# A change to a kernel

A Trainium2 kernel in Tile. Each change is traced through the code before it is run; then its result is given, and at the end why.

## The inputs

From the reference program:

~~~python
D_MODEL = 2048
BATCH = 1
SEQ = 256
DEPTH = 1
CONV_WIDTH = D_MODEL // 2
DW_CONV_SIZE = 31
SG_WIDTH = D_MODEL // 2
SG_CHUNK = 128
SG_GROUPS = 8
SG_GROUP_DIM = SG_WIDTH // SG_GROUPS
N_HEADS = D_MODEL // 128
N_KV_GROUPS = 4
HEADS_PER_GROUP = N_HEADS // N_KV_GROUPS
HEAD_DIM = D_MODEL // 32
CMP_BLOCK = 32
CMP_STRIDE = 16
CMP_HIDDEN = 4 * HEAD_DIM
SLC_BLOCK = 64
SLC_TOP_N = 16
WINDOW = 512
NSA_Q_BLOCK = 64
D_FF = 5632
FFN_CONV_SIZE = 3
A_IN = 2 * CONV_WIDTH
B_IN = 2 * SG_WIDTH
Q_IN = N_HEADS * HEAD_DIM
KV_IN = 6 * N_KV_GROUPS * HEAD_DIM
NSA_GATE_IN = 3 * N_HEADS
MERGE_IN = 3 * D_MODEL
N_IN = A_IN + B_IN + Q_IN + KV_IN + NSA_GATE_IN + MERGE_IN
EPS = 1e-6
NEG = -1e30
FORCE = 1e4
kernel_name = "hybrid_conformer_gmlp_nsa_block"
~~~

The reference program's inputs, by name, type and shape:

~~~text
x: float32 [1, 256, 2048]
norm_mix_pre: float32 [1, 2048]
norm_mix_post: float32 [1, 2048]
norm_ffn_pre: float32 [1, 2048]
norm_ffn_post: float32 [1, 2048]
w_in: float32 [1, 2048, 12848]
conv_a_w: float32 [1, 31, 1024]
conv_a_b: float32 [1, 1024]
ln_a_g: float32 [1, 1024]
ln_a_b: float32 [1, 1024]
w_a_out: float32 [1, 1024, 2048]
ln_b_g: float32 [1, 1024]
ln_b_b: float32 [1, 1024]
sg_w: float32 [1, 8, 128, 128]
sg_b: float32 [1, 8, 128]
w_b_out: float32 [1, 1024, 2048]
cmp_pe_k: float32 [1, 32, 64]
cmp_w1_k: float32 [1, 32, 64, 256]
cmp_w2_k: float32 [1, 256, 64]
cmp_pe_v: float32 [1, 32, 64]
cmp_w1_v: float32 [1, 32, 64, 256]
cmp_w2_v: float32 [1, 256, 64]
w_c_out: float32 [1, 1024, 2048]
w_o: float32 [1, 2048, 2048]
w_up: float32 [1, 2048, 11264]
ffn_conv_w: float32 [1, 3, 11264]
ffn_conv_b: float32 [1, 11264]
w_down: float32 [1, 5632, 2048]
~~~

## The kernel

This version passes the check below. Parts that the changes do not touch are left out, as marked.

~~~python
from collections import deque
from contextlib import ExitStack
import concourse.bass as bass
import concourse.tile as tile
from concourse import mybir
from concourse._compat import with_exitstack
F32 = mybir.dt.float32
R = mybir.dt.float32r
AF = mybir.ActivationFunctionType
ALU = mybir.AluOpType
AX = mybir.AxisListType
PSUM = bass.MemoryType.PSUM
D = 2048
T = 256
KT = 16
FF = 5632
NFT = FF // 128
EPS = 1e-6
EARLY = [(0, 1), (2, 3), (4, 5), (6, 7), (8, 9), (11, 12), (13, 14), (15, 16), (17, 18), (19, 20)]
LATE = []
PLAIN = [*range(22, 33), 10, 21, *range(33, NFT)]
PAIRS = EARLY + LATE
FIRST = "PPPYPPQPPYPPPQPPYPPQPPYPPQPPYPPQPP"
SECOND = "PPPRRRRWPYWPPQWPWPYGPPQPPYPPQKPYKPQKPYKBPQKK"
MADE = [(p, j) for p, steps in enumerate((FIRST, SECOND)) for j, c in enumerate(c for c in steps if c in "QY") if c == "Y"]
BA, BB, BC, BG = 2100, 2200, 2200, 2500
PR = 1000
WARM = [512] * 12 + [128] * 2
S1, S2, S3 = 6, 12, 14
TINY = 1e-30
NEG = -1e30
C_NMP, C_NFP, C_CW, C_CB, C_LG, C_LB, C_PK, C_PV, C_FW, C_FB = 0, 16, 32, 280, 288, 296, 304, 320, 336, 600
N_FP = 688
K_MK, K_CA, K_C1, K_BM, K_KM, K_RJ, K_ID, K_END = 0, 256, 288, 320, 448, 512, 516, 644
@with_exitstack
def block(ctx: ExitStack, tc: tile.TileContext, x, xf, fp, cst, rows, sgw, w1, w2, wf_a, wt_bv, wf_bu, wf_c,
          wt_vs, wf_q, wt_g, wt_p, wt_o, wf_up, wt_dn, wt_dq, out):
    nc = tc.nc
    V, S, PE, G = nc.vector, nc.scalar, nc.tensor, nc.gpsimd
    PZ = ctx.enter_context(tc.tile_pool(name="pz", bufs=1))
    P0 = ctx.enter_context(tc.tile_pool(name="p0", bufs=1))
    PH_ctx = ExitStack()
    PH = PH_ctx.enter_context(tc.tile_pool(name="ph", bufs=1, side="right"))
    PS = ctx.enter_context(tc.tile_pool(name="ps", bufs=4, space=PSUM))
    marks = set()
    PB = {}
    def banks(single, double):
        if PB:
            PB["ctx"].close()
        PB["ctx"] = ctx.enter_context(ExitStack())
        PB["pool"] = PB["ctx"].enter_context(tc.tile_pool(name=f"pb{single}{len(marks)}", bufs=single, space=PSUM))
        PB["double"] = double
    def bank(shape, name):
        return PB["pool"].tile(shape, F32, tag="bg", name=name)
    def two_banks(shape, name):
        return PB["pool"].tile(shape, F32, tag="bg2", bufs=PB["double"], name=name)
    def row(i0, n):
        return bass.AP(tensor=rows.tensor, offset=rows.offset + i0, ap=[[0, 128], [1, n]])
    bg = deque()
    debt = [0.0]
    def pump(ns):
        debt[0] = min(debt[0], 0.0) + ns if not bg else debt[0] + ns
        while bg and debt[0] > 0:
            try:
                debt[0] -= next(bg[0])
            except StopIteration:
                bg.popleft()
    uid = [0]
    behind = []
    def fetch(src, n):
        uid[0] += 1
        raw = P0.tile([128, 1024], F32, tag="wraw", bufs=5, name=f"wraw{uid[0]}")
        fetched[0] = nc.sync.dma_start(raw[:, :n], src).ins
        return raw
    fetched = [None]
    def rests(name):
        return P0.tile([128, 1152], R, tag="wlo", bufs=4, name=name)
    def spread(k):
        return k % 8 * 128 + (0, 16, 20)[(k > 0) + (k == KT - 1)]
    def split2(raw):
        hi = P0.tile([128, 1024], R, tag="whi", bufs=4, name="s" + raw.name)
        lo = rests("r" + raw.name)[:, 0:1024]
        for c in (slice(0, 512), slice(512, 1024)):
            with chained():
                a = S.activation(hi[:, c], raw[:, c], AF.Copy)
                v = V.tensor_sub(lo[:, c], raw[:, c], hi[:, c].bitcast(F32))
            chain[:] = [a.ins, v.ins]
        return hi, lo
    chain = []
    def chained():
        order = ExitStack()
        for ins in chain:
            order.enter_context(tc.issue_after(ins))
        return order
    def piece(src, n, into=None, first=None):
        raw = fetch(src, n)
        if into:
            hl = into.pop(0)
            hi, lo = hl[:, 0], hl[:, 1]
        else:
            hi = P0.tile([128, 1024], R, tag="whi", bufs=4, name=f"whi{uid[0]}")
            lo = rests(f"wlo{uid[0]}")
        with ExitStack() as order:
            if behind:
                for ins in behind.pop(0):
                    order.enter_context(tc.issue_after(ins))
            else:
                order.enter_context(tc.high_priority(offset=int(PR)))
            S.activation(hi[:, :n], raw[:, :n], AF.Copy)
            if first is None:
                V.tensor_sub(lo[:, :n], raw[:, :n], hi[:, :n].bitcast(F32))
            else:
                apart(lo, raw, hi, first)
        return hi, lo
    def apart(lo, raw, hi, first, do=None):
        for a, b, to in ((0, 128, 0), (128, 1024, 144)) if first else ((0, 896, 16), (896, 1024, 916)):
            x = (lo[:, to:to + b - a], raw[:, a:b], hi[:, a:b].bitcast(F32))
            if do:
                do(V, V.tensor_sub, *x)
            else:
                V.tensor_sub(*x)
    def granule(src, feat=False):
        return [piece(src[:, a:a + 1024], 1024, first=not a if feat else None) for a in (0, 1024)]
    def ftile(src, mov):
        hs = granule(src, True)
        ps = PS.tile([128, 2, T], F32, tag="acc", name=f"ps{uid[0]}")
        mm_f(ps, hs, mov)
        return ps
    def mm_f(ps, ws, mov):
        for run in lumps(ps, ws, mov):
            run()
    def lumps(ps, ws, mov, t=None):
        ts = slice(0, T) if t is None else slice(t * 128, t * 128 + 128)
        n = 8 * len(ws)
        m = 8 if n > 8 else 7
        def h(ks):
            for k in ks:
                c = (k % 8) * 128
                ins = PE.matmul(ps[:, :, ts], lhsT=ws[k // 8][0][:, c:c + 128], rhs=mov[:, k, :, ts],
                                start=(k == 0 and not t), stop=(k == n - 1), skip_group_check=t is not None).ins
            return ins
        def l(ks):
            for k in ks:
                c = spread(k)
                ins = PE.matmul(ps[:, 1, ts], lhsT=ws[k // 8][1][:, c:c + 128], rhs=mov[:, k, 0, ts], start=False,
                                stop=False, skip_group_check=True).ins
            return ins
        return [lambda: h(range(m)), lambda: l(range(n)), lambda: h(range(m, n))]
    pe_last = [None]
    def in_line(work, *args):
        with tc.issue_after(pe_last[0]):
            pe_last[0] = work(*args)
    def mm_t(ps, xh, xl, hi, lo, first, last):
        PE.matmul(ps, lhsT=xh, rhs=hi, start=first, stop=False)
        PE.matmul(ps, lhsT=xh, rhs=lo, start=False, stop=False)
        return PE.matmul(ps, lhsT=xl, rhs=hi, start=False, stop=last).ins
    def until(name):
        while name not in marks:
            try:
                debt[0] -= next(bg[0])
            except StopIteration:
                bg.popleft()
    def mark(name):
        marks.add(name)
        yield 0
    T1 = {}
    def fsum(ps, dst, scale=1.0, rb=None):
        t1 = T1["pool"].tile([128, T], F32, tag="q", bufs=T1["bufs"], name=f"t1_{uid[0]}")
        with tc.high_priority(offset=int(PR)):
            S.activation(t1, ps[:, 1], AF.Copy)
            V.tensor_add(t1 if rb is not None else dst, ps[:, 0], t1)
            if rb is not None:
                V.scalar_tensor_tensor(dst, t1, scale, rb, op0=ALU.mult, op1=ALU.mult)
    act_last = [None]
    def rsqrt(pool, var, n, nm):
        if n == T:
            y, t = q1("rsy" + nm), q1("rst" + nm)
        else:
            y = pool.tile([128, n], F32, tag=f"rs_y{n}", bufs=2, name="rsy" + nm)
            t = pool.tile([128, n], F32, tag=f"rs_t{n}", bufs=2, name="rst" + nm)
        act_last[0] = S.activation(y, var, AF.Sqrt).ins
        V.reciprocal(y, y)
        V.tensor_mul(t, y, y)
        V.scalar_tensor_tensor(t, t, -0.5, var, op0=ALU.mult, op1=ALU.mult)
        V.scalar_tensor_tensor(y, t, 1.5, y, op0=ALU.add, op1=ALU.mult)
        return y
    fps = PZ.tile([128, N_FP], F32, name="fps")
    idn = PH.tile([128, 128], F32, name="idn")
    P1c = ExitStack()
    P1 = P1c.enter_context(tc.tile_pool(name="p1", bufs=1))
    T1["pool"], T1["bufs"] = P1, 12
    def q1(name, shape=(128, T)):
        return P1.tile(list(shape), F32, tag="q", bufs=12, name=name)
    def s16(pool, shape, dt, name):
        return pool.tile(shape, dt, tag="s16", bufs=1 if pool is P0 else 3, name=name)
    def s8(shape, dt, name):
        return P1.tile(shape, dt, tag="s8", bufs=4, name=name)
    xt = s16(P1, [128, KT, T], F32, "xt")
    raws = []
    def xin(a, b, queue=nc.sync):
        with ExitStack() as after:
            if a >= 4:
                after.enter_context(tc.issue_after(fetched[0]))
            fetched[0] = queue.dma_start(xt[:, a:b], xf[:, a:b]).ins
    xin(0, 1, S)
    S.dma_start(fps[:, 0:C_CW], fp[:, 0:C_CW])
    xin(1, 2, S)
    raws.append(fetch(wt_bv[0, :, 0:512], 512))
    nc.sync.dma_start(raws[0][:, 512:], wt_bv[0, :, 512:])
    raws.append(fetch(wt_bv[1], 1024))
    for k in range(2, 5):
        if k % 2 == 0:
            xin(k, k + 2)
        raws.append(fetch(wt_bv[k], 1024))
    warm = PZ.tile([128, 1], F32, name="warm")
    G.memset(warm, 1.0)
# ... lines 217 to 219 left out
    wz = P1.tile([128, 512], mybir.dt.bfloat16, tag="q", bufs=12, name="wz")
    G.memset(wz, 1.0)
    wp0 = PS.tile([128, 512], F32, tag="acc", name="warm0")
    for n in WARM:
        PE.matmul(wp0[:, 0:n], lhsT=wz[:, 0:128], rhs=wz[:, 0:n], start=True, stop=True)
    cs = P1.tile([128, K_END - 128], F32, name="cs")
    ones = P1.tile([128, 128], F32, name="ones")
    G.memset(ones, 1.0 / 1024)
    def diag(r, nm):
        dg = q1(f"dg{nm}", (128, 128)) if nm[0] == "h" else small(f"dg{nm}", (128, 128))
        return dg, V.tensor_scalar(dg, ident, r, None, op0=ALU.mult).ins
    def norm1(parts, nm, n=1):
        v = PZ.tile([128, n], F32, tag=f"ssv{n}", bufs=4, name="ssv" + nm)
        V.reduce_sum(v, parts, axis=AX.X)
        variance[0] = V.tensor_scalar(v, v, 1.0 / D, EPS, op0=ALU.mult, op1=ALU.add).ins
        return rsqrt(PZ, v, n, nm)
    variance = [None]
    junk = P0.tile([128, 512], mybir.dt.bfloat16, name="junk")
    hT = PH.tile([128, KT, 2, T], R, tag="hT", name="hT")
    PH.tile([128, 120], F32, name="fill")
    def enter(k):
        w = fps[:, C_NMP + k:C_NMP + k + 1]
        with chained():
            a = S.activation(hT[:, k, 0], xt[:, k], AF.Copy, scale=w)
            v = V.scalar_tensor_tensor(hT[:, k, 1], xt[:, k], w, hT[:, k, 0].bitcast(F32), op0=ALU.mult,
                                       op1=ALU.subtract)
        chain[:] = [a.ins, v.ins]
    sq = s8([128, 4, T], F32, "sq")
    def square(k):
        i = k % 3 + 1 if k else 0
        with chained():
            a = S.activation(sq[:, i], xt[:, k], AF.Square)
            if k:
                v = V.tensor_add(sq[:, 0], sq[:, 0], sq[:, i])
                chain[:] = [a.ins, v.ins]
# ... lines 255 to 257 left out
    rh = P1.tile([128, 2], F32, name="rh")
# ... lines 259 to 263 left out
    def tables(i):
        if i == 0:
            nc.sync.dma_start(fps[:, C_CW:], fp[:, C_CW:])
            G.tensor_scalar(fps[:, C_CW:C_CB], fps[:, C_CW:C_CB], 0.5, None, op0=ALU.mult)
        elif i == 1:
            nc.sync.dma_start(cs, cst[:, 0:K_END - 128])
        elif i == 2:
            nc.sync.dma_start(rgb.rearrange("p a n -> p (a n)"), row(4096, 2048))
        elif i == 4:
            nc.sync.dma_start(rsg[:, 0], sgw)
            for g in range(8):
                G.affine_select(rsg[:, 0, g], rsg[:, 0, g], pattern=[[1, 128]], compare_op=ALU.is_ge, fill=0.0,
                                base=0, channel_multiplier=-1)
        elif i == 5:
            nc.sync.dma_start(rsg[:, 1].rearrange("p g t -> p (g t)"), row(6144, 1024))
    def rms_sum():
        ssp = bank([128, 2], "ssp")
        for t in range(2):
            in_line(lambda: PE.matmul(ssp[:, t:t + 1], lhsT=sq[:, 0, t * 128:t * 128 + 128], rhs=ones[:, 0:1],
                                      start=True, stop=True).ins)
        with tc.high_priority(offset=int(PR)):
            v = PZ.tile([128, 2], F32, tag="ssv2", bufs=4, name="ssvx")
            V.tensor_scalar(v, ssp, 1024.0 / D, EPS, op0=ALU.mult, op1=ALU.add)
            r0 = rsqrt(PZ, v, 2, "x")
            V.tensor_scalar(rh, r0, 0.5, None, op0=ALU.mult)
            return r0, [diag(r0[:, t:t + 1], f"h{t}")[0] for t in range(2)]
    def rms_all(dgs):
        rbp = bank([128, T], "rbp")
        for t in range(2):
            in_line(lambda: PE.matmul(rbp[:, t * 128:t * 128 + 128], lhsT=ones, rhs=dgs[t], start=True, stop=True).ins)
        with tc.high_priority(offset=int(PR)):
            S.activation(rb, rbp, AF.Copy, scale=1024.0)
    parts = []
    for k in range(2):
        enter(k)
        parts.append(split2(raws[k]))
    pv = {(cb, t): PS.tile([128, 512], F32, tag="acc", name=f"pv{cb}_{t}") for cb in range(2) for t in range(2)}
    tss = [slice(t * 128, t * 128 + 128) for t in range(2)]
    for k in range(KT):
        for j, cb in ((k, 0), (k, 1)) if k < 14 else ((14, 0), (15, 0)) if k == 15 else ():
            hi, lo = parts[j]
            c = slice(cb * 512, cb * 512 + 512)
            if k:
                for t in range(2):
                    ops = (pv[cb, t], hT[:, j, 0, tss[t]], hT[:, j, 1, tss[t]], hi[:, c], lo[:, c], False, j == KT - 1)
                    if k < 13:
                        mm_t(*ops)
                    elif (k, cb, t) == (13, 0, 0):
                        pe_last[0] = mm_t(*ops)
                    else:
# ... lines 314 to 322 left out
        if n < KT:
            if n >= 5:
                if n in (6, 8, 10):
                    xin(*{6: (6, 8), 8: (8, 12), 10: (12, 16)}[n])
                raws.append(fetch(wt_bv[n], 1024))
            enter(n)
            parts.append(split2(raws[n]))
            with tc.issue_after(fetched[0]):
                if n == 5:
                    nc.sync.dma_start(idn, cst[:, K_ID:K_ID + 128])
                elif n >= 9:
                    tables(n - 9)
        if k >= 4:
# ... lines 336 to 340 left out
    def gelus(cb):
        for t in range(2):
            with tc.high_priority(offset=int(PR)):
                S.activation(vb[:, t, cb * 512:cb * 512 + 512], pv[cb, t], AF.Gelu, scale=r0[:, t:t + 1])
# ... lines 345 to 352 left out
    def lnb_gen():
        mv = P1.tile([128, 2, 2], F32, name="mv")
        st = P1.tile([128, 2, 2, 6], F32, name="bst")
# ... lines 356 to 360 left out
        var = P1.tile([128, 2], F32, name="bvar")
# ... lines 362 to 364 left out
        for t in range(2):
            V.tensor_scalar(vb[:, t], vb[:, t], mv[:, t, 0:1], r[:, t:t + 1], op0=ALU.subtract, op1=ALU.mult)
            yield 600
            for c in range(2):
# ... lines 369 to 373 left out
                yield 600
    bg.append(lnb_gen())
    bg.append(mark("vb"))
    G.memset(hb[:, :, 0:30], 0.0)
    At = s16(P1, [128, 8, 2, T], R, "At")
    def conv_gen(i):
        js = (2 * i, 2 * i + 1)
        def w(j, k):
            return fps[:, C_CW + j * 31 + k:C_CW + j * 31 + k + 1]
        for j in js:
            S.activation(ca[:, j], hb[:, j, 30:286], AF.Identity, bias=fps[:, C_CB + j:C_CB + j + 1],
                         scale=w(j, 30))
        for k in range(30):
            for j in js:
                V.scalar_tensor_tensor(ca[:, j], hb[:, j, k:k + T], w(j, k), ca[:, j], op0=ALU.mult,
                                       op1=ALU.add)
                yield 400
    def lna_gen():
        def total(acc, nm):
            ps = bank([128, T], "lnp" + nm)
            PE.matmul(ps, lhsT=ones, rhs=acc, start=True, stop=True)
            return ps
# ... lines 396 to 431 left out
    BUDGET = BA
    for j in range(8):
# ... lines 434 to 442 left out
        if j % 2:
            bg.append(conv_gen(j // 2))
        pump(BUDGET)
    bg.append(lna_gen())
    bg.append(mark("A"))
    BUDGET = BB
    ub = s8([128, 8, T], F32, "ub")
    Bt_box = {}
    def sg_gen(gi):
        ps = bank([128, 2, 128], f"psg{gi}")
        for t in range(2):
            PE.matmul(ps[:, t], lhsT=vb[:, t, gi * 128:gi * 128 + 128], rhs=rsg[:, 0, gi], start=True, stop=True)
        f = q1(f"sgf{gi}", (128, 2, 128))
        V.tensor_add(f, ps, rsg[:, 1, gi][:, None, :].to_broadcast([128, 2, 128]))
        u = ub[:, gi]
        V.tensor_mul(u, u, f.rearrange("p a t -> p (a t)"))
        yield 740
        Bt = Bt_box["t"]
        S.activation(Bt[:, gi, 0], u, AF.Copy)
        V.tensor_sub(Bt[:, gi, 1], u, Bt[:, gi, 0].bitcast(F32))
        yield 350
    Bt_box["t"] = s16(P1, [128, 8, 2, T], R, "Bt")
# ... lines 465 to 475 left out
    BUDGET = BC
# ... lines 477 to 481 left out
    kcb = P1.tile([128, 2, 32], F32, name="kcb")
    vbd = P1.tile([128, 2, 4, 128], F32, name="vbd")
# ... lines 484 to 490 left out
    def cmp_prep(kv):
# ... lines 492 to 494 left out
        for c in range(4):
            tmp = q1(f"bt{kv}{c}", (128, 4, 4, 16))
            G.memset(tmp[:, :, :, 15], 0.0)
            for i in range(4):
                jj = 4 * c + i
                V.tensor_scalar(tmp[:, i, :, 0:15], kd_t[:, kv, :, 2 * jj:2 * jj + 225:16], pe[:, jj:jj + 1], None,
                                op0=ALU.add)
                yield 150
            tf = tmp.rearrange("p i g n -> p i (g n)")
            S.activation(bk[:, 4 * c:4 * c + 4, 0], tf, AF.Copy)
            V.tensor_sub(bk[:, 4 * c:4 * c + 4, 1], tf, bk[:, 4 * c:4 * c + 4, 0].bitcast(F32))
            yield 350
    def cmp_gen(kv):
# ... lines 508 to 528 left out
        hid = P1.tile([128, 2, 64], F32, tag="hid", bufs=2, name=f"hid{kv}")
        for h in range(2):
            th = P1.tile([128, 64], F32, tag="hth", bufs=2, name=f"hth{kv}{h}")
# ... lines 532 to 556 left out
    sel = P1.tile([128, 64], F32, name="sel")
    with tc.issue_after(fetched[0]):
        V.tensor_add(sel, idn[:, 0:64], idn[:, 64:128])
    for kv in range(2):
        bg.append(cmp_prep(kv))
        bg.append(cmp_gen(kv))
    kkv = s8([128, 2, 1024], F32, "kkv")
    kk = kkv[:, 0].rearrange("p (g b t) -> p g b t", g=2, b=2)
# ... lines 565 to 569 left out
    gsg = P1.tile([128, 2, 48], F32, name="gsg")
    pvs = [[PS.tile([128, 304 if b == 0 else 256], F32, tag="acc", name=f"pvs{t}{b}") for b in range(2)]
           for t in range(2)]
    for b, (w, each, a0) in enumerate(((304, 3, 0), (256, 4, KT * 304))):
        for k0 in range(0, KT, each):
            ks = range(k0, min(k0 + each, KT))
            hi, lo = piece(wt_vs[:, a0 + k0 * w:a0 + (ks[-1] + 1) * w], len(ks) * w)
            for i, k in enumerate(ks):
                c = slice(i * w, i * w + w)
                for t in range(2):
                    ts = slice(t * 128, t * 128 + 128)
                    mm_t(pvs[t][b], hT[:, k, 0, ts], hT[:, k, 1, ts], hi[:, c], lo[:, c], k == 0, k == KT - 1)
            pump(BUDGET * len(ks) * w / 2240)
        for t in range(2):
            with tc.high_priority(offset=int(PR)):
# ... lines 585 to 588 left out
    V.tensor_scalar(gsgf, gsgf, 1.0, 0.5, op0=ALU.add, op1=ALU.mult)
# ... lines 590 to 595 left out
    def cmp_attn(qt):
# ... lines 597 to 603 left out
        m = P1.tile([128, 16], F32, tag="cm", name=f"cm{qt}")
        def bc(a):
            return a[:, None, :].to_broadcast([128, 16, 16])
        def bi(a):
            return a[:, :, None].to_broadcast([128, 16, 16])
        V.tensor_add(e, psf, bc(cs[:, K_CA + qt * 16:K_CA + qt * 16 + 16]))
        V.reduce_max(m, e, axis=AX.X)
# ... lines 611 to 615 left out
        V.reduce_sum(m, e, axis=AX.X)
        V.tensor_scalar(m, m, TINY, None, op0=ALU.max)
# ... lines 618 to 629 left out
    def in_turns(work):
        last = None
        for out, lhsT, rhs, start, stop in work:
            with ExitStack() as order:
                if last is not None:
                    order.enter_context(tc.issue_after(last))
                last = PE.matmul(out, lhsT=lhsT, rhs=rhs, start=start, stop=stop, skip_group_check=True).ins
    half = [slice(0, 64), slice(64, 128)]
    class Unit:
        def __init__(self, qt, gg, br):
            self.at = qt, gg, br
            self.nm = f"{qt}{gg}{br}"
        def scores(self):
# ... lines 643 to 649 left out
            m = self.m = P1.tile([128, 2, 8], F32, tag="am", bufs=2, name="am" + self.nm)
# ... lines 651 to 707 left out
    def attn():
        units = [Unit(qt, gg, br) for qt in range(2) for gg in range(2) for br in range(2)]
        yield from units[0].scores()
        for n, u in enumerate(units):
            if n + 1 < len(units):
                yield from units[n + 1].scores()
            yield from u.weights()
            if u.at[2] == 0:
                O = bank([128, 4, 128], "O" + u.nm)
            yield from u.values(O)
    for qt in range(2):
        bg.append(cmp_attn(qt))
    def alloc_C():
        Ct_box["t"] = s16(P1, [128, 8, 2, T], R, "Ct")
        Ct_box["ep"] = s16(P1, [128, 2, 2, 4, T], F32, "ep")
        banks(2, 1)
        yield 0
    def single():
        banks(4, 0)
        yield 0
    bg.append(alloc_C())
    bg.append(attn())
    bg.append(single())
    bg.append(mark("C"))
    BUDGET = BG
    mac = s16(P0, [128, 2, D], F32, "mac")
    mix = {}
    made = tc.dram_tile([max(len(MADE), 1), 128, 2560], F32, name="made")
    def weight_sums(quads, room):
        for n in quads:
            p, j = MADE[n]
            y = room(n)
            L, U = slice(0, 512), slice(512, 1024)
# ... lines 741 to 759 left out
    MIXER = min(len(MADE), 8)
    making, now = weight_sums(range(MIXER), lambda n: P1.tile([128, 2560], F32, tag="wsum", name=f"wsum{n}")), [None]
    def branch(bi, act_of):
        for cb in range(4):
            pg = [PS.tile([128, 512], F32, tag="acc", name=f"pg{bi}{cb}{t}") for t in range(2)]
# ... lines 765 to 786 left out
            py = [PS.tile([128, 512], F32, tag="acc", name=f"py{bi}{cb}{t}") for t in range(2)]
# ... lines 788 to 816 left out
            if bi == 2:
                bg.append(mix_gen(cb))
            pump(BUDGET)
    def mix_gen(cb):
        for k in range(4 * cb, 4 * cb + 4):
            pt = bank([128, T], f"pm{k}")
            for t in range(2):
                PE.transpose(pt[:, t * 128:t * 128 + 128], mac[:, t, k * 128:k * 128 + 128], ident)
            S.activation(mix["h"][:, k], pt, AF.Copy, scale=0.5)
            V.scalar_tensor_tensor(mix["l"][:, k], pt, 0.5, mix["h"][:, k].bitcast(F32), op0=ALU.mult,
                                   op1=ALU.subtract)
            yield 500
    branch(0, lambda: Bt_box["t"])
    branch(1, lambda: At)
    until("A")
    branch(2, lambda: Ct_box["t"])
    for _ in making:
        pass
# ... lines 835 to 841 left out
    ss1 = [PZ.tile([128, 4], F32, tag="ss4", bufs=3, name=f"ss1{t}") for t in range(2)]
    ss2 = PZ.tile([128, 2, 8], F32, tag="ss8", name="ss2")[:, :, 0:4]
    po = {}
    def wo(cb, p):
        return wt_o[cb * 4 + p // 2][:, (p % 2) * 1024:(p % 2) * 1024 + 1024]
    def mm_o(cb, t, p, hl, halves=(0, 1)):
        if p == 0 and 0 in halves:
            po[cb, t] = PS.tile([128, 512], F32, tag="acc", name=f"po{cb}_{t}")
        ts = slice(t * 128, t * 128 + 128)
        for i in halves:
            k = 2 * p + i
            last = mm_t(po[cb, t], mh[:, k, ts], ml[:, k, ts], hl[0][:, i * 512:i * 512 + 512],
                        hl[1][:, i * 512:i * 512 + 512], k == 0, k == KT - 1)
        return last
# ... lines 856 to 868 left out
    seq = {}
    def fixed(eng, op, *args, **kw):
        with ExitStack() as order:
            order.enter_context(tc.high_priority())
            for ins in seq.get(eng, ()):
                order.enter_context(tc.issue_after(ins))
            seq[eng] = [op(*args, **kw).ins]
    def order_of(last):
        seq[V] = seq[S] = list(last)
    def enter2(t, k):
        pt = bank([128, 128], f"ptf{t}{k}")
        ts = slice(t * 128, t * 128 + 128)
        tr = PE.transpose(pt, y1[:, t, k * 128:k * 128 + 128], ident)
        w = fps[:, C_NFP + k:C_NFP + k + 1]
        if t == 0 and k < 14:
            order_of(order2)
        fixed(S, S.activation, h2[:, k, 0, ts], pt, AF.Copy, scale=w)
        fixed(V, V.scalar_tensor_tensor, h2[:, k, 1, ts], pt, w, h2[:, k, 0, ts].bitcast(F32), op0=ALU.mult,
              op1=ALU.subtract)
        order2[:] = seq[S] + seq[V]
        return tr.ins
    order2 = []
    HELD = [(2, 5), (2, 6), (2, 7)] + [(3, p) for p in range(8)]
# ... lines 892 to 902 left out
    h2k = PH.tile([128, 4, 2, 1024], R, tag="hT", name="h2k")
    into = [h2k[:, i] for i in range(4)] + [None] * 4 + [s8([128, 2, 1024], R, f"kept{i}") for i in range(3)]
    held = []
    ws2 = [[], []]
    for (cb, p), dst in zip(HELD, into):
        held.append(piece(wo(cb, p), 1024, None if dst is None else [dst]))
        mm_o(cb, 0, p, held[-1])
        if p == 7:
# ... lines 911 to 913 left out
    for n, (cb, p) in enumerate(HELD):
        for i in range(2):
# ... lines 916 to 919 left out
            if (n, i) == (3, 1):
                h2 = PH.tile([128, KT, 2, T], R, tag="hT", name="h2T")
            k = 2 * n + i - 7
            if k == 14:
                order_of(order2)
                fixed(S, S.activation, junk, po[3, 1], AF.Square, accum_out=ss1[1][:, 3:4])
            for k in ([k] if 0 <= k < 14 else [14, 15] if k == 14 else []):
                in_line(enter2, 0, k)
                if k % 4 == 3:
                    up = wf_up[k // 8][:, k // 4 % 2 * 1024:k // 4 % 2 * 1024 + 1024]
                    if k < 15:
                        behind.append(tuple(order2))
                        ws2[k // 8].append(piece(up, 1024, first=k % 8 < 4))
                    else:
                        raw = fetch(up, 1024)
        if p == 7 and cb == 2:
            done_o(cb, 1)
    pu2 = [PS.tile([128, 2, T], F32, tag="acc", name=f"pu{f}") for f in range(2)]
    def up_hi(f, ks, t):
        ts = slice(t * 128, t * 128 + 128)
        for k in ks:
            ins = PE.matmul(pu2[f][:, :, ts], lhsT=ws2[f][k // 8][0][:, k % 8 * 128:k % 8 * 128 + 128],
                            rhs=h2[:, k, :, ts], start=(k == 0 and t == 0), stop=(k == KT - 1 and t == 1),
                            skip_group_check=True).ins
        return ins
    def up_lo(f, ks):
        for k in ks:
            ins = PE.matmul(pu2[f][:, 1], lhsT=ws2[f][k // 8][1][:, spread(k):spread(k) + 128],
                            rhs=h2[:, k, 0], start=False, stop=False, skip_group_check=True).ins
        return ins
    def residual(c):
        cc = slice(c * 512, c * 512 + 512)
        fixed(V, V.scalar_tensor_tensor, y1[:, 1, cc], y1[:, 1, cc], r1, x2[:, 1, cc], op0=ALU.mult, op1=ALU.add)
    v1 = PZ.tile([128, 1], F32, tag="ssv1", bufs=4, name="ssvo1")
    r1 = PZ.tile([128, 1], F32, tag="rs_y1", bufs=2, name="rsyo1")
    t1 = PZ.tile([128, 1], F32, tag="rs_t1", bufs=2, name="rsto1")
    fixed(V, V.reduce_sum, v1, ss1[1], axis=AX.X)
    fixed(V, V.tensor_scalar, v1, v1, 1.0 / D, EPS, op0=ALU.mult, op1=ALU.add)
    fixed(S, S.activation, r1, v1, AF.Sqrt)
    hi, lo = P0.tile([128, 1024], R, tag="whi", bufs=4, name="whilast"), rests("wlolast")
    fixed(S, S.activation, hi, raw, AF.Copy)
    ws2[1].append((hi, lo))
    fixed(V, V.reciprocal, r1, r1)
    fixed(V, V.tensor_mul, t1, r1, r1)
    fixed(V, V.scalar_tensor_tensor, t1, t1, -0.5, v1, op0=ALU.mult, op1=ALU.mult)
    fixed(V, V.scalar_tensor_tensor, r1, t1, 1.5, r1, op0=ALU.add, op1=ALU.mult)
    quarter = [range(4 * c, 4 * c + 4) for c in range(4)]
    in_line(up_hi, 0, range(KT), 0)
    in_line(up_hi, 1, range(12), 0)
    for c in range(4):
# ... lines 970 to 974 left out
        if c == 0:
            residual(2)
            fixed(V, V.tensor_mul, y1[:, 1, 1536:], po[3, 1], rw[:, 1536:])
            in_line(up_hi, 1, range(12, KT), 0)
        elif c == 1:
            residual(3)
            apart(lo, raw, hi, False, fixed)
        if c:
            for f in range(2):
                in_line(up_hi, f, quarter[c - 1], 1)
        for f in range(2):
            in_line(up_lo, f, quarter[c])
    for f in range(2):
        in_line(up_hi, f, quarter[3], 1)
    P1c.close()
    P2 = ctx.enter_context(tc.tile_pool(name="p2", bufs=1))
    P2b_ctx = ExitStack()
    sums_of = [P2.tile([128, 2, 5, 3, 128], R, name="se")]
    early = [P2.tile([128, 11 * T], F32, tag=tag, bufs=4, name="made" + tag) for tag in ("gh", "gl")]
    gh = [P2.tile([128, 11, T], R, tag="gh", bufs=4, name=f"gh{i}") for i in range(4)]
    gl = [P2.tile([128, 11, T], R, tag="gl", bufs=4, name=f"gl{i}") for i in range(4)]
    P2b = P2b_ctx.enter_context(tc.tile_pool(name="p2b", bufs=1))
    T1["pool"], T1["bufs"] = P2b, 2
    def small(name, shape=(128, T), dt=F32):
        return P2b.tile(list(shape), dt, tag="fa", bufs=5, name=name)
    rb2 = junk.bitcast(F32)
    now[0] = junk
    ones2 = small("ones2", (128, 128))
    G.memset(ones2, 1.0)
    raw = [fetch(wf_up[2][:, a:a + 1024], 1024) for a in (0, 1024)]
    hs = []
    for i in range(2):
        hi, lo = P0.tile([128, 1024], R, tag="whi", bufs=4, name=f"whif2{i}"), rests(f"wlof2{i}")
        fixed(S, S.activation, hi, raw[i], AF.Copy)
        apart(lo, raw[i], hi, not i, fixed)
        hs.append((hi, lo))
    with ExitStack() as order:
        order.enter_context(tc.high_priority())
        for ins in seq[V] + seq[S]:
            order.enter_context(tc.issue_after(ins))
        junk3 = small("junk3", (128, 512), mybir.dt.bfloat16)
        for t in range(2):
            for c in range(4):
                xc = y1[:, t, c * 512:c * 512 + 512]
                if c % 2:
                    V.scalar_tensor_tensor(junk3, xc, 1.0, xc, op0=ALU.mult, op1=ALU.mult,
                                           accum_out=ss2[:, t, c:c + 1])
                else:
                    S.activation(junk, xc, AF.Square, accum_out=ss2[:, t, c:c + 1])
        r2 = norm1(ss2, "f", 2)
    kept_y = tc.dram_tile([128, 2, D], F32, name="kept_y")
    for t in range(2):
        G.dma_start(kept_y[:, t], y1[:, t])
    sums_of.append(s16(P0, [128, 2, 5, 3, 128], R, "se2"))
    def sums_at(j):
        return sums_of[j // 5][:, 0, j % 5], sums_of[j // 5][:, 1, j % 5]
    making = [weight_sums(range(MIXER + x, len(MADE), 2), lambda n: early[(n - MIXER) % 2]) for x in range(2)]
    pu2.append(PS.tile([128, 2, T], F32, tag="acc", name="pu2"))
    for run in lumps(pu2[2], hs, h2):
        in_line(run)
    rbp2 = bank([128, T], "rbp2")
    with tc.issue_after(pe_last[0]):
        for t in range(2):
            PE.matmul(rbp2[:, t * 128:t * 128 + 128], lhsT=ones2, rhs=diag(r2[:, t:t + 1], f"f{t}")[0], start=True,
                      stop=True)
    S.activation(rb2, rbp2, AF.Copy)
    H1, H2 = slice(0, 128), slice(128, T)
    def g2(k, ts):
        return gh[k // 11][:, k % 11, ts], gl[k // 11][:, k % 11, ts]
    def loose(eng, op, *args, **kw):
        return op(*args, **kw)
    def sums(st, a0, a1, k0, dst, do=loose):
        h, l = g2(k0, H2)
        do(V, V.tensor_add, st[:, 1], a0[:, H2], a1[:, H2])
        do(V, V.tensor_sub, st[:, 2], st[:, 1], a0[:, H1])
        do(V, V.tensor_sub, st[:, 3], a1[:, H1], st[:, 2])
        do(S, S.activation, dst[0], st[:, 1:4], AF.Copy)
        do(V, V.tensor_sub, st[:, 0], a0[:, H1], a0[:, H2])
        do(S, S.activation, h, st[:, 0], AF.Copy)
        do(V, V.tensor_sub, dst[1], st[:, 1:4], dst[0].bitcast(F32))
        do(V, V.tensor_sub, l, st[:, 0], h.bitcast(F32))
    for i in range(NFT):
        acc = []
        if i == 31:
            for steps in making:
                for _ in steps:
                    pass
        for v in range(2):
            f = 2 * i + v
            if (2 * i + v) % 3 == 0:
                for steps in making:
                    next(steps, None)
            with tc.issue_after(pe_last[0]):
                pu = pu2[f] if f < 3 else ftile(wf_up[f], h2)
            s = P2b.tile([128, T], F32, tag="fs", bufs=2, name=f"fs{f}")
            fsum(pu, s, rb=rb2)
            now[0] = s
            a = small(f"fa{f}")
            w = [fps[:, C_FW + f * 3 + k:C_FW + f * 3 + k + 1] for k in range(3)]
            S.activation(a, s, AF.Identity, bias=fps[:, C_FB + f:C_FB + f + 1], scale=w[2])
            V.scalar_tensor_tensor(a[:, 1:T], s[:, 0:T - 1], w[1], a[:, 1:T], op0=ALU.mult, op1=ALU.add)
            V.scalar_tensor_tensor(a[:, 2:T], s[:, 0:T - 2], w[0], a[:, 2:T], op0=ALU.mult, op1=ALU.add)
            acc.append(a)
        S.activation(acc[0], acc[0], AF.Silu)
        V.tensor_mul(acc[0], acc[0], acc[1])
        ts = H1 if i in [k for k, _ in EARLY] else slice(0, T)
        h, l = g2(i, ts)
        S.activation(h, acc[0][:, ts], AF.Copy)
        V.tensor_sub(l, acc[0][:, ts], h.bitcast(F32))
        for j, (k0, k1) in enumerate(EARLY):
            if i == k0:
                first = acc[0]
            elif i == k1:
                st = P2b.tile([128, 4, 128], F32, tag="st", name=f"st{j}")
                sums(st, first, acc[0], k0, sums_at(j))
    P2b_ctx.close()
    PH_ctx.close()
    P2c = ctx.enter_context(tc.tile_pool(name="p2c", bufs=1))
    P2d = ctx.enter_context(tc.tile_pool(name="p2d", bufs=1, side="right"))
    res = P2d.tile([128, 2, D], F32, name="res")
    gain = P2d.tile([128, 1024], F32, name="gain")
    ss3 = PZ.tile([128, 2, 8], F32, tag="ss8", name="ss3")
    G.memset(ss3, 0.0)
    nc.sync.dma_start(gain, row(2048, 1024))
    order_of(())
    def high(hi, x):
        fixed(S, S.activation, hi, x, AF.Copy)
    def rest(lo, x, hi):
        fixed(V, V.tensor_sub, lo, x, hi.bitcast(F32))
    def cycle(makers):
        n = [0]
        def take(name, *args):
            n[0] += 1
            return makers[(n[0] - 1) % len(makers)](name, *args)
        return take
    def spare(x):
        return lambda name, dt=R: P2d.tile([128, 1024], dt, tag=f"y{x}", name=name)
    def extra(x):
        return lambda name, dt=R: P2c.tile([128, 1024], dt, tag=f"x{x}", name=name)
    def tagged(tag, bufs, dtype):
        return [lambda name, dt=dtype: P0.tile([128, 1024], dt, tag=tag, bufs=bufs, name=name)] * bufs
    raws_of = cycle(tagged("wraw", 5, F32) + [spare(2)])
    whi = cycle(tagged("whi", 4, R) + [spare(0)])
    wlo = cycle([lambda name, dt=R: rests(name)[:, 0:1024]] * 4 + [spare(1)])
    scratch = cycle([extra(0)] + [extra(1)])
    count = [0]
    def load(src, n=1024):
        count[0] += 1
        to = raws_of(f"u{count[0]}", F32)
        nc.sync.dma_start(to[:, :n], src)
        return to
    def split(x, into=None):
        hi, lo = into or (whi(f"h{count[0]}"), wlo(f"l{count[0]}"))
        high(hi, x)
        rest(lo, x, hi)
        return hi, lo
    def weights(src, into=None):
        return split(load(src), into)
    def fourth(tag):
        return P2c.tile([128, 512], R, tag=tag, name=f"{tag}_{count[0]}")
    class Pair:
        def __init__(self, p):
            self.p = p
            main = [PS.tile([128, 512], F32, tag="acc", name=f"pd{p}a{i}") for i in range(4)]
            side = [bank([128, 512], f"pd{p}b{i}") for i in range(4)]
            if not p:
                main, side = side, main
            self.c = [main[0:2], main[2:4]]
            self.p1, self.p5, self.p6, self.p7 = side
            self.begun, self.left = set(), {}
        def mm(self, bank, a, w, last=False):
            first = id(bank) not in self.begun
            self.begun.add(id(bank))
            for j, (x, y) in enumerate(((0, 0), (0, 1), (1, 0))):
                ins = PE.matmul(bank, lhsT=a[x], rhs=w[y], start=first and j == 0, stop=last and j == 2).ins
            return ins
        def plain(self, i):
            hi, lo = weights(wt_dn[self.p, i])
            for n in range(2):
                c = slice(n * 512, n * 512 + 512)
                for t in range(2):
                    in_line(self.mm, self.c[t][n], g2(PLAIN[i], (H1, H2)[t]), (hi[:, c], lo[:, c]),
                            self.p == 0 and i == len(PLAIN) - 1)
        def quad(self, j):
            if (self.p, j) in MADE:
                m = made[MADE.index((self.p, j))]
                b, a, t = (weights(x) for x in (wt_dq[self.p, j][:, 0:1024], m[:, 0:1024], m[:, 1024:2048]))
                return self.seven(j, b, a, t, split(load(m[:, 2048:], 512)[:, 0:512], (fourth("h4"), fourth("l4"))))
            b, a = (load(wt_dq[self.p, j][:, x:x + 1024]) for x in (0, 1024))
            L, U = slice(0, 512), slice(512, 1024)
            t = scratch(f"t{self.p}{j}", F32)
            (hb, lb), (ha, la), (ht, lt) = ((whi(f"h{x}{self.p}{j}"), wlo(f"l{x}{self.p}{j}")) for x in "bat")
            h4, l4 = fourth("h4"), fourth("l4")
            high(hb, b)
            fixed(V, V.tensor_sub, t[:, L], b[:, L], a[:, U])
            fixed(V, V.tensor_sub, a[:, U], a[:, U], a[:, L])
            high(ha, a)
            rest(lb, b, hb)
            fixed(V, V.tensor_sub, t[:, U], b[:, L], a[:, U])
            high(ht, t)
            rest(la, a, ha)
            fixed(V, V.tensor_sub, b[:, U], b[:, U], t[:, U])
            high(h4, b[:, U])
            rest(lt, t, ht)
            rest(l4, b[:, U], h4)
            self.seven(j, (hb, lb), (ha, la), (ht, lt), (h4, l4))
        def seven(self, j, b, a, t, f):
            k0, k1 = PAIRS[j]
            last = j == len(PAIRS) - 1
            L, U = slice(0, 512), slice(512, 1024)
            sh, sl = sums_at(j)
            s1, s2, s4 = ((sh[:, i], sl[:, i]) for i in range(3))
            for bank_, act, (h, l), c in (
                    (self.c[0][1], s4, b, L), (self.c[0][0], g2(k1, H1), b, U),
                    (self.p1, g2(k0, H1), a, L), (self.p5, s1, a, U),
                    (self.p7, g2(k0, H2), t, L), (self.p6, s2, t, U),
                    (self.c[1][0], g2(k1, H2), f, L)):
                side = any(bank_ is x for x in (self.p1, self.p5, self.p6, self.p7))
                in_line(self.mm, bank_, act, (h[:, c], l[:, c]), last and side)
        def at(self, t, n):
            x = (2 * self.p + n) * 512
            return res[:, t, x:x + 512]
        def combine(self):
            fixed(S, S.activation, self.at(0, 0), self.p1, AF.Copy)
            fixed(V, V.tensor_add, self.at(1, 0), self.p6, self.at(0, 0))
            fixed(V, V.tensor_add, self.at(0, 1), self.p5, self.at(1, 0))
            fixed(V, V.tensor_add, self.at(1, 1), self.p7, self.at(0, 1))
            fixed(V, V.tensor_add, self.at(1, 0), self.p7, self.at(1, 0))
        def result(self, t, n, do):
            r, col = self.at(t, n), 2 * self.p + n
            do(V, V.tensor_add, r, self.c[t][n], r)
            do(S, S.activation, junk, r, AF.Square, accum_out=ss3[:, t, col:col + 1])
        def result2(self, t, n):
            r, col, ps = self.at(t, n), 2 * self.p + n, self.c[t][n]
            a, b = slice(0, 256), slice(256, 512)
            V.tensor_add(r[:, a], ps[:, a], r[:, a])
            S.activation(junk[:, a], r[:, a], AF.Square, accum_out=ss3[:, t, col:col + 1])
            V.tensor_add(r[:, b], ps[:, b], r[:, b])
            V.scalar_tensor_tensor(junk[:, b], r[:, b], 1.0, r[:, b], op0=ALU.mult, op1=ALU.mult,
                                   accum_out=ss3[:, t, col + 1:col + 2])
        def weigh(self, t, n, do=loose):
            do(V, V.tensor_mul, self.at(t, n), self.at(t, n), gain[:, n * 512:n * 512 + 512])
    def keep():
        n = len(kept)
        into = None
        if n < SECOND.count("K") - 2:
            kt = P2.tile([128, 11, T], R, tag=("gh", "gl")[n % 2], bufs=4, name=f"kept{n}")
            into = [kt[:, 4 * x:4 * x + 4].rearrange("p b c -> p (b c)") for x in range(2)]
        k = SECOND.count("P") + n
        kept.append((PLAIN[k], weights(wt_dn[1, k], into)))
    first, kept = Pair(0), []
    i = j = n = 0
    for c in FIRST:
        if c == "P":
            first.plain(i)
            i += 1
        else:
            first.quad(j)
            j += 1
    first.combine()
    second = Pair(1)
    i = j = n = 0
    for c in SECOND:
        if c == "P":
            second.plain(i)
            i += 1
        elif c == "R":
            first.result(n // 2, n % 2, fixed)
            n += 1
        elif c == "W":
            first.weigh((n - 4) // 2, n % 2, fixed)
            n += 1
        elif c == "G":
            nc.sync.dma_start(gain, row(3072, 1024))
        elif c == "B":
            yb = s16(P0, [128, 2, D], F32, "yb")
            for t in range(2):
                G.dma_start(yb[:, t], kept_y[:, t])
        elif c == "K":
            keep()
        else:
            second.quad(j)
            j += 1
    second.combine()
    P2d.tile([128, 120], F32, name="fill2")
    for t in range(2):
        for n in range(2):
            c = slice(n * 512, n * 512 + 512)
            for k, (hi, lo) in kept:
                in_line(second.mm, second.c[t][n], g2(k, (H1, H2)[t]), (hi[:, c], lo[:, c]), k == PLAIN[-1])
            if n:
                S.activation(warm, ss3[:, 0, 2:3], AF.Sqrt)
            if t and n:
                second.result2(t, n)
            else:
                second.result(t, n, loose)
            if not n:
                second.weigh(t, n)
        r3 = norm1(ss3[:, t], f"d{t}")
        with tc.issue_after(variance[0]):
            second.weigh(t, 1)
        for c in range(4):
            for x, w in ((c * 512, 512),) if c < 3 or t == 0 else ((1536, 256), (1792, 256)):
                cc = slice(x, x + w)
                V.scalar_tensor_tensor(res[:, t, cc], res[:, t, cc], r3, yb[:, t, cc], op0=ALU.mult, op1=ALU.add)
                nc.sync.dma_start(out[t, :, cc], res[:, t, cc])
def _layout(inp):
    import numpy as np
    c = np.ascontiguousarray
    f32 = np.float32
    g = {k: np.asarray(v) for k, v in inp.items()}
    w_in = g["w_in"][0]
    def feat(w, cols):
        k = w.shape[0] // 128
        w = w[:, cols].reshape(k, 128, -1, 128)
        return c(w.transpose(2, 1, 0, 3)).reshape(w.shape[2], 128, k * 128)
    def tok(w, cols):
        k = w.shape[0] // 512
        w = w[:, cols].reshape(k, 4, 128, -1, 512)
        return c(w.transpose(3, 0, 2, 1, 4)).reshape(w.shape[3] * k, 128, 2048)
    def pm(a, n):
        a = a.reshape(-1, n, 128)
        return a.transpose(2, 1, 0).reshape(128, -1)
    ar = np.arange
    a_cols = np.concatenate([np.concatenate([ar(128) + 128 * i, ar(128) + 1024 + 128 * i]) for i in range(8)])
    q_cols = np.concatenate([4096 + ar(64) + 64 * (4 * (2 * gg + r) + j)
                             for gg in range(2) for j in range(4) for r in range(2)])
    kv = 5120
    c_cols = np.concatenate([kv + ar(256), kv + 256 + ar(256), kv + 512 + ar(256), kv + 1024 + ar(256)])
    n_cols = 6656 + (ar(16)[None, :] * 3 + ar(3)[:, None]).reshape(-1)
    vs_cols = np.concatenate([kv + 768 + ar(256), n_cols, kv + 1280 + ar(256)])
    wt_vs = w_in[:, vs_cols].reshape(16, 128, 560).transpose(1, 0, 2)
    wt_vs = np.concatenate([wt_vs[:, :, 0:304].reshape(128, -1), wt_vs[:, :, 304:].reshape(128, -1)], axis=1)
    up_cols = np.concatenate([np.concatenate([ar(128) + 128 * i, FF + ar(128) + 128 * i]) for i in range(NFT)])
    c_rows = q_cols - 4096
    wt_p = np.concatenate([tok(w, slice(None)) for w in
                           (g["w_b_out"][0], g["w_a_out"][0], g["w_c_out"][0][c_rows])])
    m0 = 6704
    g_cols = np.concatenate([m0 + 2048 + ar(2048), m0 + ar(2048), m0 + 4096 + ar(2048)])
    def halves(a):
        a = a.reshape(16, 2, 64, *a.shape[2:])
        return c(a.swapaxes(0, 1).swapaxes(1, 2)).reshape(128, 16, *a.shape[3:])
    w1 = np.stack([halves(g["cmp_w1_k"][0]), halves(g["cmp_w1_v"][0])])
    w1 = w1.reshape(2, 128, 4096)
    w2 = np.stack([g["cmp_w2_k"][0], g["cmp_w2_v"][0]]).reshape(2, 2, 128, 64)
    w2 = w2.transpose(2, 0, 1, 3)
    w2 = np.concatenate([w2, w2], axis=3)
    def paired(a):
        return a[..., up_cols]
    fp = np.concatenate([
        pm(g["norm_mix_pre"][0], 16), pm(g["norm_ffn_pre"][0], 16), pm(g["conv_a_w"][0], 8),
        pm(g["conv_a_b"][0], 8), pm(g["ln_a_g"][0], 8), pm(g["ln_a_b"][0], 8),
        halves(g["cmp_pe_k"][0]), halves(g["cmp_pe_v"][0]),
        pm(paired(g["ffn_conv_w"][0]), 2 * NFT), pm(paired(g["ffn_conv_b"][0]), 2 * NFT)], axis=1)
    rows = np.concatenate([g["norm_mix_post"][0], g["norm_ffn_post"][0], g["ln_b_g"][0], g["ln_b_b"][0],
                           g["sg_b"][0].reshape(-1)])
    dn = g["w_down"][0].reshape(NFT, 128, 2, 2, 512).transpose(2, 0, 3, 1, 4)
    plain = c(dn[:, PLAIN].transpose(0, 1, 3, 2, 4)).reshape(2, len(PLAIN), 128, 1024)
    k0, k1 = [k for k, _ in PAIRS], [k for _, k in PAIRS]
    quads = np.concatenate([dn[:, k1, 1], dn[:, k1, 0], dn[:, k0, 0], dn[:, k0, 1]], axis=3)
    cst = np.zeros((128, K_END), f32)
    p = ar(128)
    cst[:, K_ID:K_ID + 128] = np.eye(128)
    cst[:, K_MK + 128:K_MK + 256] = np.where(p[None, :] <= p[:, None], 0.0, NEG)
    n = ar(16)
    for qt in range(2):
        ok = (16 * n[None, :] + 31 <= qt * 128 + p[:, None]) & (n[None, :] < 15)
# ... lines 1342 to 1355 left out
def kernel(**inputs):
# ... lines 1357 to 1362 left out
    for name, a in lay.items():
        arrays[f"in_{name}_dram"] = a
        args.append(nc.dram_tensor(f"in_{name}_dram", a.shape, mybir.dt.from_np(a.dtype), kind="ExternalInput").ap())
    args.append(nc.dram_tensor("out_0_dram", (2, 128, D), F32, kind="ExternalOutput").ap())
# ... lines 1367 to 1371 left out
~~~

## The check

Each version is built for the chip and then run in the instruction-level simulator with its race detector on. The run must end, and the outputs must be finite and agree with the reference within bounds. A version can fail by a data race, a semaphore race, a deadlock, NaN or inf, wrong values, a read of memory that it has not written, or a refusal by the build. The simulator fills memory that was never written with NaN and refuses most reads of bytes that still belong to an earlier tile. Tile gives a tile its slot at its first write; tiles of one tag take their slots in the order in which the code first writes them, while other ready work may be reordered; a deadlock over slots is found when the kernel is built.

## Change 1, to the kernel above

~~~diff
--- before.py
+++ after.py
@@ -17,11 +17,11 @@
 NFT = FF // 128
 EPS = 1e-6
 EARLY = [(0, 1), (2, 3), (4, 5), (6, 7), (8, 9), (11, 12), (13, 14), (15, 16), (17, 18), (19, 20)]
-LATE = []
-PLAIN = [*range(22, 33), 10, 21, *range(33, NFT)]
+LATE = [(22, 23), (24, 25), (26, 27)]
+PLAIN = [*range(28, 33), 10, 21, *range(33, NFT)]
 PAIRS = EARLY + LATE
-FIRST = "PPPYPPQPPYPPPQPPYPPQPPYPPQPPYPPQPP"
-SECOND = "PPPRRRRWPYWPPQWPWPYGPPQPPYPPQKPYKPQKPYKBPQKK"
+FIRST = "PPPYPLYPQPLYPQPYPLYPQPYPQPYPQPYPPP"
+SECOND = "PPPRRRRWYWPWYWPYGYPYPYPYPYKPYKYKYPKBPYYKK"
 MADE = [(p, j) for p, steps in enumerate((FIRST, SECOND)) for j, c in enumerate(c for c in steps if c in "QY") if c == "Y"]
 BA, BB, BC, BG = 2100, 2200, 2200, 2500
 PR = 1000
@@ -1093,6 +1093,7 @@
     P2d = ctx.enter_context(tc.tile_pool(name="p2d", bufs=1, side="right"))
     res = P2d.tile([128, 2, D], F32, name="res")
     gain = P2d.tile([128, 1024], F32, name="gain")
+    sums_of.append(P2c.tile([128, 2, len(LATE), 3, 128], R, name="sl"))
     ss3 = PZ.tile([128, 2, 8], F32, tag="ss8", name="ss3")
     G.memset(ss3, 0.0)
     nc.sync.dma_start(gain, row(2048, 1024))
@@ -1113,10 +1114,10 @@
         return lambda name, dt=R: P2c.tile([128, 1024], dt, tag=f"x{x}", name=name)
     def tagged(tag, bufs, dtype):
         return [lambda name, dt=dtype: P0.tile([128, 1024], dt, tag=tag, bufs=bufs, name=name)] * bufs
-    raws_of = cycle(tagged("wraw", 5, F32) + [spare(2)])
-    whi = cycle(tagged("whi", 4, R) + [spare(0)])
-    wlo = cycle([lambda name, dt=R: rests(name)[:, 0:1024]] * 4 + [spare(1)])
-    scratch = cycle([extra(0)] + [extra(1)])
+    raws_of = cycle(tagged("wraw", 5, F32) + [spare(0)])
+    whi = cycle(tagged("whi", 4, R))
+    wlo = cycle([lambda name, dt=R: rests(name)[:, 0:1024]] * 4)
+    scratch = cycle([extra(0)])
     count = [0]
     def load(src, n=1024):
         count[0] += 1
@@ -1214,6 +1215,13 @@
                                    accum_out=ss3[:, t, col + 1:col + 2])
         def weigh(self, t, n, do=loose):
             do(V, V.tensor_mul, self.at(t, n), self.at(t, n), gain[:, n * 512:n * 512 + 512])
+    def late(j):
+        k0, k1 = LATE[j]
+        tmp = scratch(f"sums{j}", F32)
+        a = tmp[:, 0:512].rearrange("p (k t) -> p k t", k=2)
+        gi, gk = divmod(k0, 11)
+        fixed(V, V.tensor_add, a, gh[gi][:, gk:gk + 2].bitcast(F32), gl[gi][:, gk:gk + 2].bitcast(F32))
+        sums(tmp[:, 512:].rearrange("p (s t) -> p s t", s=4), a[:, 0], a[:, 1], k0, sums_at(len(EARLY) + j), fixed)
     def keep():
         n = len(kept)
         into = None
@@ -1228,6 +1236,9 @@
         if c == "P":
             first.plain(i)
             i += 1
+        elif c == "L":
+            late(n)
+            n += 1
         else:
             first.quad(j)
             j += 1
~~~

### Trace

1. The diff, hunk by hunk.
 - Constants: `LATE` gains (22,23), (24,25), (26,27). `PLAIN` drops 22..27. `FIRST` and `SECOND` are new strings, so `MADE` and the shape of `made` change; `PAIRS` and the shape of `wt_dq` change with `LATE`, and the shape of `wt_dn` with `PLAIN`.
 - New tile `sl` in `P2c`, appended to `sums_of`.
 - `raws_of` uses `spare(0)` (tag y0). `whi` and `wlo` lose their spares (y0, y1), and `scratch` is x0 alone.
 - New function `late(j)`: reads `gh[2]` and `gl[2]`, and writes x0, `sl` and the H2 half of row k0.
 - New letter L in the `FIRST` loop.

2. Counts. `PLAIN` has 5+2+11 = 18 entries. `FIRST` has P = 18, Y = 8, Q = 5, L = 3, so 13 quads, which is `len(PAIRS)`. `SECOND` has P = 12, K = 6, Y = 13, R = 4, W = 4. P plus K is 18, so `keep` takes PLAIN[12..17] = 38..43. The four W give n = 4..7, hence (0,0),(0,1),(1,0),(1,1), all before G replaces `gain`. Every block is consumed once.

3. Stop flags. `last = j == len(PAIRS) - 1` is j = 12. In pair 0 that is the final Y, in pair 1 the second of `YY`; both precede `combine`. Pair 0's main banks stop at `i == len(PLAIN) - 1` = 17, the last P. Pair 1's stop at `k == PLAIN[-1]` = 43, the last kept entry. `begun` gives one start per bank, and each bank is its own tile, so no group clears another's bits.

4. Does `sums_at(10..12)` land inside `sl`? `sums_of` holds `se`, then `se2`, then `sl`; 10//5 = 2 and j%5 = 0, 1, 2, against dimension `len(LATE)` = 3. `[:, 0, 0]` is [128,3,128], the shape of `st[:, 1:4]`. The `sl` append comes after `se2`'s, so the index is right.

5. Operands of `late`. For j = 0, 1, 2, divmod gives gi = 2 and gk = 0, 2, 4. `gh[2][:, gk:gk+2]` is [128,2,256], and `a` is 512 columns seen as k=2, t=256. The other 512 columns become s=4, t=128, as `sums` indexes. All are fp32 SBUF views starting at partition 0, so the two-input VectorE quadrant rule is kept. The R destinations are written by ACT copy or `tensor_sub`, as for early pairs.

6. Who writes rows 22..27 before `late` reads them? In the FFN loop `ts = H1 if i in [k for k, _ in EARLY] else slice(0, T)`: these are not EARLY rows, so both halves are written in h and l. Adding h and l recovers the activation up to the rounding of l. `sums` then replaces row k0's H2 by a0[H1] − a0[H2], the quantity early pairs keep there. Does any consumer still want the old H2? `PLAIN` no longer names 22..27, and `seven` wants the difference for k0 and the whole row for k1. k1 is untouched.

7. Are the late sums ready before use? The quad order in `FIRST` is Y0, L0, Y1, Q2, L1, Y3, Q4, Y5, L2, Y6, Q7, Y8, Q9, Y10, Q11, Y12. All three L precede j = 10. Tile records the write of `sl` and of the gh halves against the PE reads.

8. Can one x0 slot deadlock? A late tile is last touched by `V.tensor_sub(l, ...)`, and a Q's `t` by `rest(lt, t, ht)`. The next x0 tile is first written later on the same `fixed` VectorE chain, so its release depends only on older work. No cycle.

9. Can four `whi`/`wlo` slots deadlock? A Y or Q takes three of each plus h4/l4 before its matmuls. The fourth slot, and those reused, belong to earlier steps whose matmuls precede in `in_line` and need nothing newer. K5 and K6 hold two slots to the end, but nothing follows them. `keep` uses `n < SECOND.count("K") - 2` = 4, so K1..K4 go to gh/gl slots.

10. Are those slots free in time? kept0 (gh) comes after j = 7 and nine P, PLAIN 10 being P number 6. Rows 0..10 have had all their readers (j = 0..4 and 10), so `gh[0]` can be released. kept1 takes `gl[0]` alike. kept2 follows j = 9, and PLAIN 21 was P number 7, so `gh[1]` is done. kept3 finds `gl[1]` done. `yb` takes the single `s16` slot in P0 from `se2`, whose last reader is j = 9, before B. Every wait points backward.

11. `MADE` has 8+13 = 21 entries. MIXER stays 8 and covers exactly pair 0, so the P1 phase makes them. The rest, 8..20, go in turns to `early[0]` (seven) and `early[1]` (six). The body of `weight_sums` is left out; the printed drain at i == 31 exhausts both generators whatever their yield count. `gh[3]`, the fifth tile of its tag, is first written at i = 33, after all uses of `early` in program order. Each `early` tile is 2816 words for 2560. `made` has 21 rows, and `quad` reads it by `MADE.index`, after the writes.

12. Space. P2c: 9216 (`sl`) + 4096 + 2048·2 = 17408, was 12288. P2d: 16384 + 4096 + 4096 + 480 = 25056, was 33248. The sum is 42464 against 45536 before. The sides P2c and P2d grow toward each other, and `PH_ctx.close()` precedes both, so the fit is easier.

13. Names: `sums0..2` and `sl` are new. In Y, `fourth` is evaluated after `load`, so its count differs each time. `late(n)` uses n reset by `i = j = n = 0`.

14. Numerics. Three more pairs in the seven-product form add cancellation error on 6 of 44 blocks. The operands are still hi/lo split, so the growth is small beside what ten pairs already give. The layout's `quads` slice uses `PAIRS` for k0 and k1, so weights and activations correspond.

15. Weighing. No count, slot or shape disagrees. The riskiest new access is the in-place overwrite of row k0's H2 after reading it in `late`; it is closed by `PLAIN` starting at 28 and by `V.tensor_add` into `a` coming first on the `fixed` chain. The remaining doubt lies in the unseen `weight_sums` lines and the bounds. The forecast is a pass.

Verdict before the run: it passes the check (chance of passing: 87 in 100).

### Result

The version passed the check.

## Why change 1 passed

A near version deadlocked:

~~~text
DeadlockException: Deadlock detected!
Tile yb_15016 (needed by I-15017, InstDMACopy from kernel.py::1263) is waiting for a slot of tag 's16' of pool 'p0' (bufs=1); all of that tag's slots are held by se2_8118.
Tile kept2_14880 (needed by I-14883, InstActivation from kernel.py::875) is waiting for a slot of tag 'gh' of pool 'p2' (bufs=4); all of that tag's slots are held by gh1_8070, gh2_8071, gh3_8072, kept0_14744.
Tile u114_14971 (needed by I-14972, InstDMACopy from kernel.py::1125) is waiting for a slot of tag 'y0' of pool 'p2d' (bufs=1); all of that tag's slots are held by u108_14903.
[cut]
~~~

From that version to this one:

~~~diff
--- before.py
+++ after.py
@@ -22,5 +22,5 @@
 PAIRS = EARLY + LATE
 FIRST = "PPPYPLYPQPLYPQPYPLYPQPYPQPYPQPYPPP"
-SECOND = "PPPRRRRWYWPWYWPYGYPYPYKPYKPYKYPKYPBYPYYKK"
+SECOND = "PPPRRRRWYWPWYWPYGYPYPYPYPYKPYKYKYPKBPYYKK"
 MADE = [(p, j) for p, steps in enumerate((FIRST, SECOND)) for j, c in enumerate(c for c in steps if c in "QY") if c == "Y"]
 BA, BB, BC, BG = 2100, 2200, 2200, 2500
~~~

The easiest place to break is the `gh` slot that `kept2` takes in `keep()`. Tag `gh` has `bufs=4`. When K number 3 comes, `kept0` has one slot and `gh1`, `gh2` and `gh3` hold the others.

`gh[1]` holds rows 11 to 21. Its last readers are quads j = 5 to 9 (pair (19, 20) is j = 9) and PLAIN 21, which is P number 7. In this version's `SECOND`, nine quads in pair 1 after `Y` number 1, that is through j = 9, stand before K number 3, so every wait points backward.

In the near version K number 3 follows j = 7. The message shows `kept2` needed by an InstActivation while `gh1`, `gh2`, `gh3` and `kept0` hold the tag. That activation is `high`, issued through `fixed(S, ...)`, whose `issue_after` puts the splits of quads 8 and 9 behind it. Their matmuls are the reads that would free `gh1`: a cycle.

`yb` waits for `se2`, which quads 8 and 9 also read, and `u114` waits for `u108`; both are likely knock-on waits. The rule on slots and first writes comes from the check's text, the holders from the message, and the order from the code.

On a chip. No chip run of this version is shown, and a pass in the simulator leaves that open.

The trace in hindsight. The forecast was right. Step 10 decided it: "kept2 follows j = 9, and PLAIN 21 was P number 7", which recounts correctly; its first half is exactly the condition the near version breaks. It also placed B after `se2`'s last reader, j = 9. Step 11 used the left-out body of `weight_sums`, and step 14 estimated rounding without a bound; the pass settles both for this check. The run also bears out that the pools fit, as step 12 concluded, and the slot reasoning in steps 8 and 9.

To carry over. When a schedule string is reordered so that kept weights reuse activation slots, list for each kept tile the last quad and last plain step that read the tile it replaces, and check that both stand before it, since the `fixed` chain puts all later splits behind its first write.
